# Start of the mLSTM scan on PE: the waits before the first key transposes

A Trainium2 kernel in raw Bass, reviewed for correctness before it was run.

## The reference

~~~python
import jax
import jax.numpy as jnp
from jax import lax
import numpy as np
D_MODEL = 1024
BATCH = 1
SEQ = 1024
DEPTH = 2
CTX_LEN = 256
GRID_W = 64
N_MIXERS = 2
EPS = 1e-6
N_MOD = 6
POOL_WINDOWS = (2, 4, 8, 16)
POOL_GROUPS = 4
POOL_GROUP_DIM = D_MODEL // POOL_GROUPS
MLSTM_HEADS = 8
MLSTM_V_DIM = D_MODEL // MLSTM_HEADS
MLSTM_QK_DIM = MLSTM_V_DIM // 2
MLSTM_QK_WIDTH = MLSTM_HEADS * MLSTM_QK_DIM
MLSTM_V_WIDTH = MLSTM_HEADS * MLSTM_V_DIM
MLSTM_IN_WIDTH = 2 * MLSTM_QK_WIDTH + 2 * MLSTM_V_WIDTH + 4 * MLSTM_HEADS
MLSTM_CHUNK = 64
D_FF = ((8 * D_MODEL // 3 + 255) // 256) * 256
CONV_K = 3
N_POOL_LAYERS = (DEPTH + 1) // 2
N_MLSTM_LAYERS = DEPTH // 2
kernel_name = 'hybrid_pool_mlstm_dit_block'
def _rms_norm(x, g):
    xf = x.astype(jnp.float32)
    y = xf * lax.rsqrt(jnp.mean(xf * xf, axis=-1, keepdims=True) + EPS)
    return (y * g.astype(jnp.float32)).astype(x.dtype)
def _modulation(cond, w, b):
    m = jax.nn.silu(cond) @ w + b
    return jnp.split(m[:, None, :], N_MOD, axis=-1)
def _modulate(h, g, shift, scale):
    return _rms_norm(h, g) * (1 + scale) + shift
def _dwconv_grid(x, w, b, grid):
    B, N, F = x.shape
    R, W = grid
    y = lax.conv_general_dilated(x.reshape(B, R, W, F), w.astype(x.dtype), (1, 1), 'SAME',
                                 dimension_numbers=('NHWC', 'HWIO', 'NHWC'), feature_group_count=F)
    return y.reshape(B, N, F) + b
def _pool_mixer(h, w_groups, scale, grid):
    B, N, D = h.shape
    R, W = grid
    hf = h.astype(jnp.float32).reshape(B, R, W, POOL_GROUPS, POOL_GROUP_DIM)
    csum = jnp.cumsum(hf, axis=2)
    csum = jnp.pad(csum, ((0, 0), (0, 0), (1, 0), (0, 0), (0, 0)))
    pos = np.arange(W)
    outs = []
    for gi, win in enumerate(POOL_WINDOWS):
        lo = np.clip(pos - win // 2, 0, W)
        hi = np.clip(pos - win // 2 + win, 0, W)
        inv_cnt = (1.0 / (hi - lo)).astype(np.float32)[:, None]
        cg = csum[:, :, :, gi]
        mean = (jnp.take(cg, hi, axis=2) - jnp.take(cg, lo, axis=2)) * inv_cnt
        outs.append(mean - hf[:, :, :, gi])
    y = jnp.stack(outs, axis=3).astype(h.dtype)
    y = jnp.einsum('brwgi,gio->brwgo', y, w_groups)
    return y.reshape(B, N, D) * scale
def _mlstm_inputs(h, w_in, b_gate, conv_w, conv_b, grid):
    B, N, _ = h.shape
    z = h @ w_in
    qk, v, o, gates = jnp.split(z, [2 * MLSTM_QK_WIDTH, 2 * MLSTM_QK_WIDTH + MLSTM_V_WIDTH,
                                    2 * MLSTM_QK_WIDTH + 2 * MLSTM_V_WIDTH], axis=-1)
    qk = jax.nn.silu(_dwconv_grid(qk, conv_w, conv_b, grid))
    q, k = jnp.split(qk, 2, axis=-1)
    def heads(a, d):
        return a.reshape(B, N, MLSTM_HEADS, d).transpose(0, 2, 1, 3).astype(jnp.float32)
    q = heads(q, MLSTM_QK_DIM)
    k = heads(k, MLSTM_QK_DIM) * (MLSTM_QK_DIM ** -0.5)
    v = heads(v, MLSTM_V_DIM)
    gates = (gates + b_gate).astype(jnp.float32).reshape(B, N, 4, MLSTM_HEADS).transpose(2, 0, 3, 1)
    return (q, k, v, o, gates[0], gates[1],
            jax.nn.log_sigmoid(gates[2]), jax.nn.log_sigmoid(gates[3]))
def _mlstm_chunkwise(q, k, v, ig, lf, state0, with_output):
    B, H, T, dk = q.shape
    dv = v.shape[-1]
    L = MLSTM_CHUNK
    nc = T // L
    q = q.reshape(B, H, nc, L, dk)
    k = k.reshape(B, H, nc, L, dk)
    v = v.reshape(B, H, nc, L, dv)
    ig = ig.reshape(B, H, nc, L)
    b = jnp.cumsum(lf.reshape(B, H, nc, L), axis=-1)
    b_last = b[..., -1]
    g = b_last[..., None] - b + ig
    g_max = jnp.max(g, axis=-1)
    w_end = jnp.exp(g - g_max[..., None])
    c_chunk = jnp.einsum('bhcsk,bhcsv,bhcs->bhckv', k, v, w_end)
    n_chunk = jnp.einsum('bhcsk,bhcs->bhck', k, w_end)
    def step(carry, xs):
        C, n, m = carry
        bl, gm, cc, ncnk = xs
        m_new = jnp.maximum(bl + m, gm)
        a = jnp.exp(bl + m - m_new)
        e = jnp.exp(gm - m_new)
        C_new = a[..., None, None] * C + e[..., None, None] * cc
        n_new = a[..., None] * n + e[..., None] * ncnk
        return (C_new, n_new, m_new), (C, n, m)
    xs = (jnp.moveaxis(b_last, -1, 0), jnp.moveaxis(g_max, -1, 0),
          jnp.moveaxis(c_chunk, 2, 0), jnp.moveaxis(n_chunk, 2, 0))
    state_f, (c_prev, n_prev, m_prev) = lax.scan(step, state0, xs)
    if not with_output:
        return None, state_f
    c_prev = jnp.moveaxis(c_prev, 0, 2)
    n_prev = jnp.moveaxis(n_prev, 0, 2)
    m_prev = jnp.moveaxis(m_prev, 0, -1)
    mask = np.tril(np.ones((L, L), dtype=bool))
    log_d = jnp.where(mask, b[..., :, None] - b[..., None, :] + ig[..., None, :], -jnp.inf)
    inter_log = b + m_prev[..., None]
    m_t = jnp.maximum(inter_log, jnp.max(log_d, axis=-1))
    d_w = jnp.exp(log_d - m_t[..., None])
    a_t = jnp.exp(inter_log - m_t)
    s = jnp.einsum('bhctk,bhcsk->bhcts', q, k) * d_w
    num = jnp.einsum('bhcts,bhcsv->bhctv', s, v) + a_t[..., None] * jnp.einsum('bhctk,bhckv->bhctv', q, c_prev)
    den = jnp.sum(s, axis=-1) + a_t * jnp.einsum('bhctk,bhck->bhct', q, n_prev)
    h = num / jnp.maximum(jnp.abs(den), jnp.exp(-m_t))[..., None]
    return h.reshape(B, H, T, dv), state_f
def _mlstm_mixer(h, w_in, b_gate, conv_w, conv_b, w_out, grid, state_f0, state_b0, with_output):
    q, k, v, o, ig_f, ig_b, lf_f, lf_b = _mlstm_inputs(h, w_in, b_gate, conv_w, conv_b, grid)
    h_f, st_f = _mlstm_chunkwise(q, k, v, ig_f, lf_f, state_f0, with_output)
    flip = lambda a: jnp.flip(a, axis=2)
    h_b, st_b = _mlstm_chunkwise(flip(q), flip(k), flip(v), flip(ig_b), flip(lf_b), state_b0, with_output)
    if not with_output:
        return None, st_f, st_b
    hs = h_f + flip(h_b)
    B, H, N, dv = hs.shape
    hs = hs.transpose(0, 2, 1, 3).reshape(B, N, H * dv).astype(h.dtype)
    return (jax.nn.sigmoid(o) * hs) @ w_out, st_f, st_b
def _zero_state(batch):
    return (jnp.zeros((batch, MLSTM_HEADS, MLSTM_QK_DIM, MLSTM_V_DIM), jnp.float32),
            jnp.zeros((batch, MLSTM_HEADS, MLSTM_QK_DIM), jnp.float32),
            jnp.zeros((batch, MLSTM_HEADS), jnp.float32))
def _conv_ffn(h, w_in, conv_w, conv_b, w_out, grid):
    u, g = jnp.split(h @ w_in, 2, axis=-1)
    g = _dwconv_grid(g, conv_w, conv_b, grid)
    return (jax.nn.silu(g) * u) @ w_out
def setup_inputs(seed: int = 0) -> dict:
    key = jax.random.key(seed)
    ks = jax.random.split(key, 20)
    nrm = jax.random.normal
    f32 = jnp.float32
    b_gate = jnp.concatenate([0.1 * nrm(ks[10], (N_MLSTM_LAYERS, 2 * MLSTM_HEADS), f32),
                              3.0 + 0.5 * nrm(ks[11], (N_MLSTM_LAYERS, 2 * MLSTM_HEADS), f32)], axis=-1)
    return {
        'x': nrm(ks[0], (BATCH, SEQ, D_MODEL), f32),
        'c': nrm(ks[1], (BATCH, D_MODEL), f32),
        'ctx': nrm(ks[2], (BATCH, CTX_LEN, D_MODEL), f32),
        'c_ctx': nrm(ks[3], (D_MODEL,), f32),
        'mod_w': nrm(ks[4], (DEPTH, D_MODEL, N_MOD * D_MODEL), f32) * D_MODEL ** -0.5,
        'mod_b': 0.02 * nrm(ks[5], (DEPTH, N_MOD * D_MODEL), f32),
        'norm_g': 1.0 + 0.05 * nrm(ks[6], (DEPTH, 4, D_MODEL), f32),
        'pool_w': nrm(ks[7], (N_POOL_LAYERS, POOL_GROUPS, POOL_GROUP_DIM, POOL_GROUP_DIM), f32) * POOL_GROUP_DIM ** -0.5,
        'pool_scale': 1.0 + 0.05 * nrm(ks[8], (N_POOL_LAYERS, D_MODEL), f32),
        'mlstm_w_in': nrm(ks[9], (N_MLSTM_LAYERS, D_MODEL, MLSTM_IN_WIDTH), f32) * D_MODEL ** -0.5,
        'mlstm_b_gate': b_gate,
        'mlstm_conv_w': nrm(ks[12], (N_MLSTM_LAYERS, CONV_K, CONV_K, 1, 2 * MLSTM_QK_WIDTH), f32) / CONV_K,
        'mlstm_conv_b': 0.02 * nrm(ks[13], (N_MLSTM_LAYERS, 2 * MLSTM_QK_WIDTH), f32),
        'mlstm_w_out': nrm(ks[14], (N_MLSTM_LAYERS, MLSTM_V_WIDTH, D_MODEL), f32) * MLSTM_V_WIDTH ** -0.5,
        'ffn_w_in': nrm(ks[15], (DEPTH, D_MODEL, 2 * D_FF), f32) * D_MODEL ** -0.5,
        'ffn_conv_w': nrm(ks[16], (DEPTH, CONV_K, CONV_K, 1, D_FF), f32) / CONV_K,
        'ffn_conv_b': 0.02 * nrm(ks[17], (DEPTH, D_FF), f32),
        'ffn_w_out': nrm(ks[18], (DEPTH, D_FF, D_MODEL), f32) * D_FF ** -0.5,
    }
def reference(x, c, ctx, c_ctx, mod_w, mod_b, norm_g, pool_w, pool_scale, mlstm_w_in, mlstm_b_gate,
              mlstm_conv_w, mlstm_conv_b, mlstm_w_out, ffn_w_in, ffn_conv_w, ffn_conv_b, ffn_w_out):
    B, N, _ = x.shape
    ROWS = N // GRID_W
    grid_x = (ROWS, GRID_W)
    grid_c = (1, ctx.shape[1])
    for i in range(DEPTH):
        last = i == DEPTH - 1
        j = i // N_MIXERS
        use_pool = i % N_MIXERS == 0
        ctx_out = not last
        ctx_read = ctx_out or not use_pool
        sh1, sc1, gt1, sh2, sc2, gt2 = _modulation(c, mod_w[i], mod_b[i])
        hx = _modulate(x, norm_g[i, 0], sh1, sc1)
        if ctx_read:
            csh1, csc1, cgt1, csh2, csc2, cgt2 = _modulation(c_ctx[None, :], mod_w[i], mod_b[i])
            hc = _modulate(ctx, norm_g[i, 0], csh1, csc1)
        if use_pool:
            yx = _pool_mixer(hx, pool_w[j], pool_scale[j], grid_x)
            yc = _pool_mixer(hc, pool_w[j], pool_scale[j], grid_c) if ctx_out else None
        else:
            z0 = _zero_state(B)
            yc, st_f, st_b = _mlstm_mixer(hc, mlstm_w_in[j], mlstm_b_gate[j], mlstm_conv_w[j], mlstm_conv_b[j],
                                          mlstm_w_out[j], grid_c, z0, z0, ctx_out)
            yx, _, _ = _mlstm_mixer(hx, mlstm_w_in[j], mlstm_b_gate[j], mlstm_conv_w[j], mlstm_conv_b[j],
                                    mlstm_w_out[j], grid_x, st_f, st_b, True)
        x = x + gt1 * _rms_norm(yx, norm_g[i, 1])
        fx = _conv_ffn(_modulate(x, norm_g[i, 2], sh2, sc2), ffn_w_in[i], ffn_conv_w[i], ffn_conv_b[i], ffn_w_out[i], grid_x)
        x = x + gt2 * _rms_norm(fx, norm_g[i, 3])
        if ctx_out:
            ctx = ctx + cgt1 * _rms_norm(yc, norm_g[i, 1])
            fc = _conv_ffn(_modulate(ctx, norm_g[i, 2], csh2, csc2), ffn_w_in[i], ffn_conv_w[i], ffn_conv_b[i], ffn_w_out[i], grid_c)
            ctx = ctx + cgt2 * _rms_norm(fc, norm_g[i, 3])
    return x
_drawn_inputs = setup_inputs
def setup_inputs(seed=0):
    import zlib
    import numpy as np
    out = dict(_drawn_inputs(seed))
    spreads = {}
    factors = {'ctx': 2.817, 'mlstm_conv_b': 5.006, 'ffn_conv_b': 5.22}
    for name, (base, spread) in spreads.items():
        noise = np.random.default_rng([zlib.crc32(name.encode()), seed]).standard_normal(out[name].shape)
        drawn = base * np.exp(spread * noise) if base else spread * noise
        out[name] = jnp.asarray(drawn.astype(out[name].dtype))
    for name, factor in factors.items():
        out[name] = (out[name] * factor).astype(out[name].dtype)
    return out
~~~

## The kernel before

This version failed with a data race:

~~~text
PsumBankConflict: PSUM bank conflict (core 0): PE WRITE(ps) and the earlier Activation READ(ps) both use PSUM bank 5, partitions 0-31, and nothing orders them: the earlier instruction is Activation instruction #672 and engine PE is only synchronized with Activation instructions through #671. Two engines may not access one 2048-byte PSUM bank within the same 32-partition quadrant at the same time, reads included and whether or not their bytes overlap (here partitions 0-127 on Activation and 0-127 on PE): the bank is one single-ported RAM per partition and the hardware does not arbitrate. On trn2 the NEFF runs to completion and NRT reports TRAINIUM_NC_ERROR_TYPE_PSUM_COLLISION (NRT_EXEC_COMPLETED_WITH_ERR, code 1004), a colliding read can return corrupted data and a colliding Activation or DVE write is mostly dropped; measured for every pairing of a PE write, an Activation read or write and a DVE read or write in one block, clean across quadrants and across banks. Order the two with a semaphore wait, or put them on different banks. (neuron-cc's scheduler fences such pairs, in a pass concourse does not run; Tile serializes the accesses to each PSUM bank.)
Prior Instruction I-9724 : ACT Activation wait:S[stage_out1]>=544 out=[dt.float32@stage_100_set+256:[[512, 128], [1, 256]]] in=[dt.float32@ps_set+2560:[[4096, 128], [1, 256]], 0, 1, 0] func=ActivationFunctionType.Sigmoid  update:S[stage_ready]++1
[cut]
~~~

Parts that the change does not touch are left out, as marked.

~~~python
from contextlib import ExitStack
import numpy as np
import concourse.bass as bass
from concourse import mybir
F32 = mybir.dt.float32
F32R = mybir.dt.float32r
ALU = mybir.AluOpType
ACT = mybir.ActivationFunctionType
P = 128
D = 1024
KT = D // P
TX = 1024
TC = 256
GRID = {"x": (16, 64), "c": (1, 256)}
TOK = {"x": TX, "c": TC}
DFF = 2816
FT = DFF // P
HEADS = 8
CH = 128
NCH = (TX + TC) // CH
EPS = 1e-6
WINDOWS = (2, 4, 8, 16)
PAD = 8
WT = 3072
CREDIT = 2
MASKED = -1e30
MODR = 24
MODW = 256
MSEQ = (("o", 0), ("qk", 0), ("o", 1), ("qk", 1), ("o", 2), ("qk", 2), ("v", 0), ("qk", 3), ("v", 1), ("v", 2), ("v", 3), ("o", 3))
T_GATE, T_SCAN = 7, 8
K_FFN0, K_FFNC, K_MIN, K_MOUT = 0, FT, 2 * FT, 2 * FT + len(MSEQ)
K_GATE = K_MIN + T_GATE
K_FFN1 = K_MOUT + 3
def out_index(K):
    return K if K < K_MIN else K_MIN if K == K_GATE else K - len(MSEQ) + 1
def out_turn(K):
    return K // 2 + 1 if K < K_MIN else K_MIN // 2 + 1 if K == K_GATE else K // 2 + 1 - (6, 5)[K % 2]
PM_MODB, PM_G, PM_PS, PM_MCV, PM_GB, PM_EPS = 0, 96, 160, 168, 248, 249
N_PRM = 250
# ... lines 40 to 64 left out
PASSES = [Pass(0, 0, K_FFN0, 0, 0),
          Pass(1, 1, K_FFN1, 2 * FT, FT + 3)]
K_ORDER = (4, 5, 6, 7, 0, 1, 2, 3)
POST_AT, PRE_AT = 3, 13
def build(nc, a):
    with ExitStack() as ctx:
        sems = {}
        def sem(name):
            if name not in sems:
                sems[name] = ctx.enter_context(nc.semaphore(name))
# ... lines 75 to 78 left out
        H_HI, H_LO, Y_AT, RAW, W_HI, W_LO, WORK = 0, 32768, 65536, 98304, 122880, 147456, 172032
        SMALL = WORK + 32768
# ... lines 81 to 129 left out
        NT = NCH * CH
        GA = W_HI
# ... lines 132 to 166 left out
        ps = ctx.enter_context(nc.psum_tensor("ps", [P, 8, 512], F32))
        def scratch(name, shape):
            return nc.dram_tensor(name, shape, F32, kind="Internal").ap()
# ... lines 170 to 221 left out
        sec_index = {u: i for i, u in enumerate(second)}
        evacs = []
        for t, (kind, i) in enumerate(MSEQ):
            if kind != "qk":
                evacs += [(t, kind, 256 * i, n) for n in range(2 if kind == "o" else 0, NCH)]
        evac_of = [[e for e, ev in enumerate(evacs) if ev[0] == t] for t in range(len(MSEQ))]
        run = [16 * ((len(evacs) + 1 - b) // 2) for b in range(2)]
        def evac_bank(e):
            return (2, 3, 0, 1)[e % 4] if e < 8 else 5 + e % 3
        def qk_bank(m):
            return 2 * ((m + 1) % 2)
        def in_use(K):
# ... lines 234 to 237 left out
            t = K - K_MIN
            if t < len(MSEQ):
                kind, i = MSEQ[t]
                if kind == "qk":
                    return [("qk_done", 2 * i + 2)] if i < 2 else [("kc_done", 2 * i - 2)]
                got = [("vo_done", evac_of[t][-1] + 1)]
                return got + ([("unit_done", len(units)), ("state_ready", 8 * len(units))] if t >= len(MSEQ) - 2 else [])
            return [("mo_part", 8 * (K - K_MOUT + 1))]
        block = ctx.enter_context(nc.Block())
        @block.sync
        def _(sp):
# ... lines 249 to 296 left out
            for j in range(2, FT):
                K = K_FFNC + j
# ... lines 299 to 306 left out
            for t in range(1, len(MSEQ) + 2):
                K = K_MIN + t
# ... lines 309 to 316 left out
            sp.wait_ge(sem("rows_out"), 80)
            sp.wait_ge(sem("vo_done"), evac_of[len(MSEQ) - 2][-1] + 1)
            for dr in range(2):
                for par in range(2):
# ... lines 321 to 326 left out
            for i in range(2):
                sp.wait_ge(sem(f"stage_out{i}"), run[i])
            sp.wait_ge(sem("vo_done"), len(evacs))
            sp.dma_start(masks[:], a["masks"]).then_inc(sem("mask_in"), 16)
            sp.wait_ge(sem("state_zero"), 2)
            for u, (dr, n) in enumerate(units):
# ... lines 333 to 348 left out
                if u in sec_index:
# ... lines 350 to 352 left out
                    sp.dma_start(och[:, i % 2, :], o_scr[n - 2]).then_inc(sem(f"o_in{i % 2}"), 16)
            tile(K_MOUT + 2, a["mlstm_w"][len(MSEQ) + 2], K_MOUT % 2)
            sp.wait_ge(sem("gated"), 8)
            load_mod(FT)
# ... lines 357 to 370 left out
        def _(pe):
# ... lines 372 to 494 left out
                    project_in(i * 2 + 1, 1, i * 2 + 1 if with_mod else None)
                    project_out(i * 2, 0)
                    project_in(i * 2 + 2, 0, i * 2 + 2 if with_mod else None)
                    project_out(i * 2 + 1, 1)
                project_in(FT - 1, 1, FT - 1 if with_mod else FT + 1)
                project_out(FT - 2, 0)
                if between is not None:
                    between()
                project_out(FT - 1, 1)
            def ctx_in(j, after=None):
                K = K_FFNC + j
                pe.wait_ge(sem("lo_in"), K + 1 + CREDIT)
                if j == 0:
                    pe.wait_ge(sem("hc_in"), 32)
                for part in range(2):
                    if j == 0:
                        pe.wait_ge(sem("tap_done"), 8 * FT)
                    else:
                        pe.wait_ge(sem("c_tap" if part == 0 else "c_prod"), 2 * j if part == 0 else j)
                    for k in range(KT):
                        ws = slice(1024 * part + P * k, 1024 * part + P * k + P)
                        mm = triple(ps[:, part, 0:TC], w_hi[:, K % 2, ws], w_lo[:, K % 2, ws],
                                    hc_hi[:, k, :], hc_lo[:, k, :], k == 0, k == KT - 1)
                        if k == KT - 1:
                            mm.then_inc(sem("c_g" if part == 0 else "w_in_used"), 1)
                        if after is not None:
                            after(8 * part + k)
            def ctx_out(j, after=None):
                K = K_FFNC + j
                pe.wait_ge(sem("c_alo"), j + 1)
                pe.wait_ge(sem("lo_out"), K + 1 + CREDIT)
                if j == 0:
                    pe.wait_ge(sem("y_added"), 8 * FT + 8)
                for d in range(KT):
                    ws = slice(2048 + P * d, 2048 + P * d + P)
                    out = ps[:, 4 + d // 2, TC * (d % 2):TC * (d % 2) + TC]
                    whi, wlo = w_hi[:, K % 2, ws], w_lo[:, K % 2, ws]
                    ahi, alo = ac_hi[:, j % 2, :], ac_lo[:, j % 2, :]
                    pe.matmul(out, whi, ahi, start=(j == 0 and d % 2 == 0), stop=False, skip_group_check=True)
                    pe.matmul(out, whi, alo, start=False, stop=False, skip_group_check=True)
                    mm = pe.matmul(out, wlo, ahi, start=False, stop=(j == FT - 1), skip_group_check=True)
                    if d == KT - 1:
                        mm.then_inc(sem("w_out_used"), 1)
                    if after is not None:
                        after(16 + d)
            def ctx_ffn():
                def first_sums(step):
                    if step % 3 == 1 and step // 3 < KT:
                        sums("x_ffn0", TX, step // 3, step // 3 + 1)
                ctx_in(1, first_sums)
                ctx_out(0, first_sums)
                for j in range(2, FT):
                    ctx_in(j)
                    if j == 2:
                        spread("x_ffn0", TX)
                    if POST_AT < j <= POST_AT + KT:
                        sums("x_pre1", TX, j - POST_AT - 1, j - POST_AT)
                    if j == PRE_AT - 1:
                        spread("x_pre1", TX)
                    ctx_out(j - 1)
            pe.wait_ge(sem("const_in"), 8 * 16)
            pe.wait_ge(sem("ones_ready"), 1)
            pe.wait_ge(sem("pick_ready"), 4)
            pe.wait_ge(sem("cpad_ready"), 1)
            norm("c_in", TC)
            sums("x_in", TX)
            mod_round(0, 0, 3)
            spread("x_in", TX)
            mod_round(0, 3)
            for g in range(4):
                mod_round(1, g, g + 1)
                mixer("c", g)
            sums("c_mix", TC)
            mod_round(1, 4, 5)
            mixer("x", 0)
            mod_round(1, 5, 6)
            mixer("x", 1)
            mod_round(1, 6)
            spread("c_mix", TC)
            mod_round(2, 0, 3)
            mixer("x", 2)
            mod_round(2, 3)
            norm("c_pre2", TC)
            mixer("x", 3)
            norm("x_mix", TX)
            norm("x_pre2", TX)
            p0, p1 = PASSES
            def first_of_ctx():
                ctx_in(0)
                pe.wait_ge(sem("mod1_done"), FT)
                pe.wait_ge(sem("a_done"), FT)
                mod_columns(True)
            ffn(p0, 8 * pres["x_pre2"], first_of_ctx)
            ctx_ffn()
            def m_weights(t):
                K = K_MIN + t
                pe.wait_ge(sem("lo_in"), K + 1 + CREDIT)
                def wcol(part, k, b, n):
                    return (w_hi if part == 0 else w_lo)[:, K % 2, 256 * k + P * b:256 * k + P * (b + n)]
                return wcol
            def vo_step(out, n, wcol, k, first, last):
                hi, lo, t0 = (hx_hi, hx_lo, (n - 2) * CH) if n >= 2 else (mc_hi, mc_lo, n * CH)
                pe.matmul(out, hi[:, k, t0:t0 + CH], wcol(0, k, 0, 2), start=first, stop=False)
                pe.matmul(out, hi[:, k, t0:t0 + CH], wcol(1, k, 0, 2), start=False, stop=False)
                return pe.matmul(out, lo[:, k, t0:t0 + CH], wcol(0, k, 0, 2), start=False, stop=last)
            def vo_out(e):
                return ps[:, evac_bank(e), 0:256]
            def vo_tile(t, behind_chunk=None):
                wcol = m_weights(t)
                for e in evac_of[t]:
                    n = evacs[e][3]
                    if e < 8:
                        if e < 4:
                            continue
                        pe.wait_ge(sem("stage_ready"), e - 3)
                    elif e < 11:
                        pe.wait_ge(sem("y_copied"), 4)
                    else:
                        pe.wait_ge(sem("stage_ready"), e - 2)
                    for k in range(KT):
                        mm = vo_step(vo_out(e), n, wcol, k, k == 0, k == KT - 1)
                    mm.then_inc(sem("vo_done"), 1)
                    if behind_chunk is not None and e == evac_of[t][3]:
                        behind_chunk()
            def first_chunks(i0, i1):
                wcol = m_weights(0)
                for i in range(i0, i1):
                    k = K_ORDER[i]
                    pe.wait_ge(sem("pre_lo"), 8 * pres["x_pre1"] + i + 1)
                    for e in range(4):
                        if i == 0 and e == 2:
                            pe.wait_ge(sem("c_prod"), FT)
                        mm = vo_step(vo_out(e), evacs[e][3], wcol, k, i == 0, i == KT - 1)
                        if i == KT - 1:
                            mm.then_inc(sem("vo_done"), 1)
            def qk_tile(t, norm_c=None):
                wcol = m_weights(t)
                for b in range(2):
                    m = 2 * MSEQ[t][1] + b
                    if m >= 2:
                        pe.wait_ge(sem("qtap_done"), 8 * (m - 1))
                    else:
                        pe.wait_ge(sem("stage_ready"), 6 + 2 * b)
                    for i in range(2 * KT):
                        c, k = i // KT, i % KT
                        mm = triple(ps[:, qk_bank(m) + c, :], wcol(0, k, b, 1), wcol(1, k, b, 1),
                                    hx_hi[:, k, 512 * c:512 * c + 512], hx_lo[:, k, 512 * c:512 * c + 512],
                                    k == 0, k == KT - 1)
                        if i == 2 * KT - 1:
                            mm.then_inc(sem("qk_done"), 1)
                        if norm_c is not None and b == 0 and 4 <= i < 4 + KT:
                            sums(norm_c, TC, i - 4, i - 3)
                        if norm_c is not None and b == 1 and i == KT:
                            spread(norm_c, TC)
                    if m >= 4:
                        if m == 4:
                            pe.wait_ge(sem("mc_split"), 1)
                        if m >= 5:
                            pe.wait_ge(sem("kctap_done"), 2 * (m - 4))
                        for k in range(KT):
                            mm = triple(ps[:, 4, 0:TC], wcol(0, k, b, 1), wcol(1, k, b, 1), mc_hi[:, k, :], mc_lo[:, k, :],
                                        k == 0, k == KT - 1)
                        mm.then_inc(sem("kc_done"), 1)
            def project_gates():
                s = K_GATE % 2
                pe.wait_ge(sem("lo_out"), out_index(K_GATE) + 1 + CREDIT)
                pe.wait_ge(sem("qtap_done"), 8 * 8)
                for part, (T, hi, lo) in enumerate(((512, hx_hi, hx_lo), (512, hx_hi, hx_lo), (TC, mc_hi, mc_lo))):
                    t0 = 512 if part == 1 else 0
                    for k in range(KT):
                        ws = slice(2048 + P * k, 2048 + P * k + P)
                        mm = triple(ps[:, part, 0:T], w_hi[:, s, ws], w_lo[:, s, ws],
                                    hi[:, k, t0:t0 + T], lo[:, k, t0:t0 + T], k == 0, k == KT - 1)
                mm.then_inc(sem("gates_done"), 1)
            def gate_columns():
                pe.wait_ge(sem("gates_ready"), 2)
                for n in range(NCH):
                    for i, name in enumerate(("gates", "logf", "gem")):
                        b = 3 * n + i
                        src = gk[name][0:64, n * CH:n * CH + CH] if n < 2 else gx[name][0:64, (n - 2) * CH:(n - 1) * CH]
                        mm = pe.transpose(ps[:, b // 8, 64 * (b % 8):64 * (b % 8) + 64], src, ident[0:64, 0:64])
                mm.then_inc(sem("gcols_done"), 1)
            first_chunks(0, 4)
            ctx_out(FT - 1)
            first_chunks(4, KT)
            for t, (kind, i) in enumerate(MSEQ):
                if kind == "qk":
                    qk_tile(t, {0: "c_ffn", 1: "c_pre1"}.get(i))
                else:
                    vo_tile(t, gate_columns if t == len(MSEQ) - 1 else None)
                if t == T_SCAN:
                    project_gates()
            def k_tile(n, pair):
                return k_x[:, pair, (n - 2) * CH:(n - 1) * CH] if n >= 2 else k_c[:, pair, n * CH:(n + 1) * CH]
            def front(u):
                dr, n = units[u]
                if u >= 1:
                    pe.wait_ge(sem("kw_ready"), u)
                else:
                    pe.wait_ge(sem("cols_ready"), 4)
                for pair in range(4):
                    mm = pe.transpose(ps[:, 5, P * pair:P * pair + P], k_tile(n, pair), ident[:])
                mm.then_inc(sem("kt_done"), 1)
                if n >= 2:
                    i = x_index[u]
                    done = sum(1 for v in second if v <= u - 3)
                    if i >= 1:
                        pe.wait_ge(sem("sd_ready"), i)
                    if done:
                        pe.wait_ge(sem("glo_ready"), done)
                    for pair in range(4):
                        for par in range(2):
                            r = slice(64 * par, 64 * par + 64)
                            t = slice((n - 2) * CH, (n - 1) * CH)
                            mm = pe.matmul(ps[:, par, P * pair:P * pair + P], k_x[r, pair, t], q_x[r, pair, t],
                                           start=True, stop=True)
                    mm.then_inc(sem("s_done"), 1)
            def back(u):
                dr, n = units[u]
                pe.wait_ge(sem(f"v_in{u % 2}"), 16 * (u // 2 + 1))
                if n >= 2:
                    i = x_index[u]
                    pe.wait_ge(sem("sd_ready"), i + 1)
                    pe.wait_ge(sem("qa_ready"), i + 1)
                    if i >= 1:
                        pe.wait_ge(sem("hs_ready"), i)
                    pe.wait_ge(sem("state_ready"), 8 * (u - 1))
                    for h in range(HEADS):
                        pair, par = h // 2, h % 2
                        out = ps[:, 2 + h // 3, (P + 1) * (h % 3):(P + 1) * (h % 3 + 1)]
                        pe.matmul(out, dmat[:, x_index[u] % 3, 4 * par + pair, :], vch[:, u % 2, h, :], start=True, stop=False)
                        mm = pe.matmul(out, qa[:, x_index[u] % 3, pair, :], state[:, dr, h, :], start=False, stop=True)
                    mm.then_inc(sem("num_done"), 1)
                pe.wait_ge(sem("kw_ready"), u + 1)
                if u >= 1:
                    pe.wait_ge(sem("state_ready"), 8 * u)
                for h in range(HEADS):
                    pair, par = h // 2, h % 2
                    out = ps[64 * par:64 * par + 64, 6 + pair // 3, (P + 1) * (pair % 3):(P + 1) * (pair % 3 + 1)]
                    mm = pe.matmul(out, kw[:, u % 2, 64 * h:64 * h + 64], vch[:, u % 2, h, :], start=True, stop=True)
                mm.then_inc(sem("unit_done"), 1)
            def turn(u):
                if u not in sec_index:
                    return
                i = sec_index[u]
                pe.wait_ge(sem("gated"), i + 1)
                pe.wait_ge(sem("sd_ready"), sum(1 for v in x_units if v <= u + 2))
                if i >= 1:
                    pe.wait_ge(sem("glo_ready"), i)
                for h in range(HEADS):
                    mm = pe.transpose(ps[:, h // 4, P * (h % 4):P * (h % 4) + P], tmp[:, i % 2, P * h:P * h + P], ident[:])
                mm.then_inc(sem("turned"), 1)
            front(0)
            for u in range(len(units)):
                if u + 1 < len(units):
                    front(u + 1)
                back(u)
                if u >= 1:
                    turn(u - 1)
            turn(len(units) - 1)
            pe.wait_ge(sem("glo_ready"), 8)
            for t in range(3):
                K = K_MOUT + t
                s = K % 2
                ks = range(3 * t, min(3 * t + 3, KT))
                pe.wait_ge(sem("lo_in"), K + 1 + CREDIT)
                pe.wait_ge(sem("lo_out"), K + 1 + CREDIT)
                for d in range(KT):
                    pe.wait_ge(sem("y_added"), 8 * (FT + t) + d + 7)
                    for c in range(2):
                        for k in ks:
                            ws = slice(1024 * (k - 3 * t) + P * d, 1024 * (k - 3 * t) + P * d + P)
                            gh, gl = g_hi[:, 4 * c:4 * c + 4, k, :], g_lo[:, 4 * c:4 * c + 4, k, :]
                            mm = triple(ps[:, 4 + 2 * (d % 2) + c, :], w_hi[:, s, ws], w_lo[:, s, ws], gh, gl,
                                        k == ks[0], k == ks[-1])
                    mm.then_inc(sem("mo_part"), 1)
            norm("x_mlstm", TX)
            norm("x_pre2b", TX)
            ffn(p1, 8 * pres["x_pre2b"])
            pe.wait_ge(sem("mod1_done"), MODR + 1)
            pe.wait_ge(sem("a_done"), 2 * FT)
            mod_columns(True)
            norm("x_out", TX)
        @block.scalar
        def _(act):
            own = [0]
            def chain(ins):
                own[0] += 1
                ins.then_inc(sem("act_own"), 1)
            def own_done():
                act.wait_ge(sem("act_own"), own[0])
            def square(key, T, k, src):
                act.wait_ge(sem("sq_used"), 8 * norms[key] + k + 1)
                act.activation(squares(key, k)[:, 0:T], src(k), ACT.Square).then_inc(sem("sq_ready"), 1)
            def deviation(key, T):
                N = norms[key]
                act.wait_ge(sem("sq_used"), 8 * N + 8 + CREDIT)
                act.activation(root_of(key)[:, 0:T // 4], ssq(key, T), ACT.Sqrt, bias=prmc(PM_EPS), scale=1.0 / D)\
                    .then_inc(sem("std_ready"), 1)
            def norm(key, T, src, ready):
                for k in range(KT):
                    ready(k)
                    square(key, T, k, src)
                deviation(key, T)
            def mod_round(r):
                act.wait_ge(sem("modw_used"), KT * (r + 1))
                if r >= 1:
                    act.wait_ge(sem("modcol_ready"), r)
                act.activation(modrow[:], ps[:, 0, :], ACT.Copy).then_inc(sem("modrow_ready"), 1)
                act.wait_ge(sem("modcol_ready"), r + 1)
                view = ps[:, 2, :].rearrange("p (b g x) -> p g b x", b=4, g=4)
                for s in range(2):
                    ins = act.activation(modt[:, s, 16 * r:16 * r + 16].rearrange("p (g b) -> p g b", b=4),
                                         view[:, :, :, s], ACT.Copy)
                ins.then_inc(sem("mod_done"), 1)
            def mixer(s, g):
                src, dst = (mix_in_x, mix_out_x) if s == "x" else (mix_in_c, mix_out_c)
                chunks, w = (2, 512) if s == "x" else (1, TC)
                first = KT if s == "x" else 0
                for k in (2 * g, 2 * g + 1):
                    act.wait_ge(sem("pooled"), first + k + 1)
                    act.activation(src[:, k, :], src[:, k, :], ACT.Copy, scale=derived(0, 0, s, k)).then_inc(sem("mix_in_ready"), 1)
                for i in range(2 * g * chunks, 2 * (g + 1) * chunks):
                    d, c = i // chunks, i % chunks
                    act.wait_ge(sem("mix_done"), first + i + 1)
                    act.activation(dst[:, d, c * w:c * w + w], ps[:, 4 + i % 2, 0:w], ACT.Copy, scale=prmc(PM_PS + d))\
                        .then_inc(sem("mix_out_ready"), 1)
            def norm_mix(s):
                dst, first, chunks = (mix_out_x, KT, 2) if s == "x" else (mix_out_c, 0, 1)
                norm(f"{s}_mix", TOK[s], lambda k: dst[:, k, :],
                     lambda k: act.wait_ge(sem("mix_out_ready"), first + chunks * (k + 1)))
            def norm_pre(key, s, src, post, dst=None, counter=None):
                def ready(k):
                    act.wait_ge(sem("post_done"), 8 * post + k + 1)
                    if dst is not None:
                        act.dma_start(dst[:, k, :], src[:, k, :]).then_inc(sem(counter), 16)
                norm(key, TOK[s], lambda k: src[:, k, :], ready)
            def pre_hi(key, s, layer, which, src, dst, k0=0, k1=KT):
                n = pres[key]
                for k in range(k0, k1):
                    act.wait_ge(sem("pre_t"), 8 * n + k + 1)
                    act.activation(dst[:, k, :], src[:, k, :], ACT.Identity, bias=shift(layer, which, s, k))\
                        .then_inc(sem("pre_hi"), 1)
            def hi_in(turn, used, slot):
                act.wait_ge(sem(f"raw_in{slot}"), turn)
                act.wait_ge(sem("w_in_used"), used)
                act.activation(w_hi[:, slot, 0:2048], raw[:, slot, 0:2048], ACT.Copy).then_inc(sem("hi_in"), 1)
            def hi_out(turn, used, slot):
                act.wait_ge(sem(f"raw_out{slot}"), turn)
                act.wait_ge(sem("w_out_used"), used)
                act.activation(w_hi[:, slot, 2048:WT], raw[:, slot, 2048:WT], ACT.Copy).then_inc(sem("hi_out"), 1)
            def hi_part(K, part):
                slot = K % 2
                act.wait_ge(sem(f"raw_{part}{slot}"), 16 * (K // 2 + 1 if part == "in" else out_turn(K)))
                held = [("w_out_used", 2 * FT + CREDIT)] if K == K_GATE and part == "out" else in_use(K - 2)
                for name, count in held:
                    if not (part == "in" and name == "w_out_used" or part == "out" and name == "w_in_used"):
                        act.wait_ge(sem(name), count)
                cs = slice(0, 2048) if part == "in" else slice(2048, WT)
                act.activation(w_hi[:, slot, cs], raw[:, slot, cs], ACT.Copy).then_inc(sem(f"hi_{part}"), 1)
            def hi_tile(K):
                hi_part(K, "in")
                hi_part(K, "out")
            def mod_columns(c):
                return act.activation(modt[:].rearrange("p s (c b) -> p s c b", b=2)[:, :, c + MODR, :],
                                      ps[:, 3, MODW:MODW + 4].rearrange("p (b x) -> p x b", x=2), ACT.Copy)
            def ffn(p):
                def mod_rows(c):
                    alone = isinstance(c, int) and c in (0, FT)
                    if alone:
                        act.wait_ge(sem("modw1_used"), c + 1)
                    else:
                        act.wait_ge(sem("modcol1_ready"), c)
                    ins = act.activation(modrow1[:], ps[:, 3, 0:MODW], ACT.Copy)
                    if not alone:
                        ins = mod_columns(c - 1)
                    ins.then_inc(sem("mod1_done"), 1)
                def tile(j, par, last=False, mod_round_of=None):
                    act.wait_ge(sem("g_done"), j + (p.n0 + 1))
                    if not (isinstance(j, int) and j + p.n0 == 0):
                        act.wait_ge(sem("a_done"), j + p.n0)
                    cv = fcv[:, j + p.layer * FT, :] if not isinstance(j, int) else fcv[:, p.layer * FT + j, :]
                    act.activation(acc[:, 0:p.T], bank(0, p.T), ACT.Identity, bias=cv[:, 9:10], scale=cv[:, 4:5])\
                        .then_inc(sem("acc_ready"), 1)
                    if mod_round_of is not None:
                        mod_rows(mod_round_of)
                    s = (p.k0 + par + 1) % 2
                    c = (p.k0 + par + 1) // 2 + 1
                    turn = (j - par) * 8 + 16 * c if not isinstance(j, int) else 16 * ((p.k0 + j + 1) // 2 + 1)
                    if not last:
                        hi_in(turn, j + (p.j0 + 2), s)
                    act.wait_ge(sem("tap_done"), j * 8 + (p.tap0 + 8))
                    act.activation(acc[:, 0:p.T], acc[:, 0:p.T], ACT.Silu).then_inc(sem("silu_done"), 1)
                    act.wait_ge(sem("a_done"), j + (p.n0 + 1))
                    act.wait_ge(sem("w_out_used"), j + (p.j0 + 1))
                    act.activation(a_hi[:, par, :], prod[:, par, :], ACT.Copy).then_inc(sem("a_hi_ready"), 1)
                    if not last:
                        hi_out(turn - 16 * p.index * (6, 5)[s], j + (p.j0 + 2), s)
                with_mod = p.index == 0
                tile(0, 0, mod_round_of=0 if with_mod else FT)
                with act.Fori(0, FT // 2 - 1) as i:
# ... lines 896 to 915 left out
            def ctx_ffn():
                for j in range(FT):
                    K = K_FFNC + j
# ... lines 919 to 1022 left out
            def evac(e):
                _, kind, c0, n = evacs[e]
                act.wait_ge(sem("vo_done"), e + 1)
                if e >= 2:
                    act.wait_ge(sem(f"stage_out{e % 2}"), 16 * (e // 2))
                act.activation(stage[:, e % 2, :], ps[:, evac_bank(e), 0:256], ACT.Copy if kind == "v" else ACT.Sigmoid)\
                    .then_inc(sem("stage_ready"), 1)
                act.wait_ge(sem("stage_ready"), e + 1)
                dst = v_scr[n] if kind == "v" else o_scr[n - 2]
                act.dma_start(dst[:, c0:c0 + 256], stage[:, e % 2, :]).then_inc(sem(f"stage_out{e % 2}"), 16)
# ... lines 1033 to 1067 left out
            for t, (kind, i) in enumerate(MSEQ):
                if t != 1 and t != 3 and t < len(MSEQ) - 1:
                    hi_part(K_MIN + t + 1, "in")
                    if K_MIN + t + 1 == K_GATE:
# ... lines 1072 to 1083 left out
                elif t == 0:
                    evac_tile(t, (3,), y_copies)
                elif t == len(MSEQ) - 1:
                    evac_tile(t, (4,), gate_columns)
                else:
# ... lines 1089 to 1102 left out
                    else:
                        evac_tile(t)
                    if t == len(MSEQ) - 2:
                        exp_gates()
            def turned(u):
# ... lines 1108 to 1115 left out
            decay(0)
            for u in range(len(units)):
                if u + 1 < len(units):
                    decay(u + 1)
                if u >= 1:
                    turned(u - 1)
            turned(len(units) - 1)
            for t in range(3):
                hi_tile(K_MOUT + t)
# ... lines 1125 to 1133 left out
        def _(dve):
# ... lines 1135 to 1141 left out
            def root(key, T):
                N = norms[key]
# ... lines 1144 to 1151 left out
            def pool(s, src, dst, k0=0, k1=KT):
                T = TOK[s]
                R, W = GRID[s]
# ... lines 1155 to 1455 left out
            dve.wait_ge(sem("rows_out"), 80)
            dve.wait_ge(sem("vo_done"), len(evacs))
            dve.memset(state[:], 0.0).then_inc(sem("state_zero"), 1)
            dve.memset(vch[:, :, :, P:P + 1], 1.0).then_inc(sem("state_zero"), 1)
# ... lines 1460 to 1528 left out
            front(0)
            for u in range(len(units)):
                if u + 1 < len(units):
                    front(u + 1)
                back(u)
                if u >= 1:
                    turned(u - 1)
            turned(len(units) - 1)
            for t in range(3):
                lo_tile(K_MOUT + t)
# ... lines 1539 to 1551 left out
        def _(pool):
# ... lines 1553 to 1596 left out
            pool.tensor_tensor(mc_lo[:], y_c[:], mc_hi[:].bitcast(F32), ALU.subtract).then_inc(sem("mc_split"), 1)
            for t in range(6, len(MSEQ)):
                lo_tile(K_MIN + t)
            for u, (dr, n) in enumerate(units):
                if n >= 2:
# ... lines 1602 to 1607 left out
                    pool.tensor_tensor(qa[:, x_index[u] % 3], qa[:, x_index[u] % 3], q_x[:, :, (n - 2) * CH:(n - 1) * CH], ALU.mult)\
                        .then_inc(sem("qa_ready"), 1)
                for v in ([u - 2] if u < len(units) - 1 else [u - 2, u - 1, u]):
                    if v in sec_index:
                        i = sec_index[v]
# ... lines 1613 to 1623 left out
_INS = ["x", "ctx", "ccol", "prm", "fcv", "ident", "fold", "inv_x", "inv_c", "pool_w", "modw", "modw1", "ffn_w", "mlstm_w", "masks"]
def lay_out(x, c, ctx, c_ctx, mod_w, mod_b, norm_g, pool_w, pool_scale, mlstm_w_in, mlstm_b_gate,
# ... lines 1626 to 1645 left out
    a["fold"] = np.ascontiguousarray(np.tile(np.eye(32, 2, dtype=f), (4, 1)))
# ... lines 1647 to 1675 left out
def kernel(**inputs):
# ... lines 1677 to 1680 left out
    args = {n: nc.dram_tensor(f"in_{n}", arrays[n].shape, F32, kind="ExternalInput").ap() for n in _INS}
    args["out"] = nc.dram_tensor("out_x", (P, KT, TX), F32, kind="ExternalOutput").ap()
# ... lines 1683 to 1687 left out
~~~

## The change

The mLSTM scan begins with `front(0)`, where PE transposes the first chunk's keys into PSUM bank 5. The v/o projections just before it rotate through banks 5, 6 and 7 and are emptied by the scalar engine. The change makes PE also wait until every projection chunk has been copied to `stage`, so that the transposes enter a bank that no other engine is still reading.

~~~diff
--- before.py
+++ after.py
@@ -691,8 +691,9 @@
                 if u >= 1:
                     pe.wait_ge(sem("kw_ready"), u)
                 else:
                     pe.wait_ge(sem("cols_ready"), 4)
+                    pe.wait_ge(sem("stage_ready"), len(evacs))
                 for pair in range(4):
                     mm = pe.transpose(ps[:, 5, P * pair:P * pair + P], k_tile(n, pair), ident[:])
                 mm.then_inc(sem("kt_done"), 1)
                 if n >= 2:
~~~

## The check

The check is the build for the chip, then a run in the instruction-level simulator with its race detector on. The run must end, and the outputs must be finite and agree with the reference within bounds. The ways it can end:

A. it passes
B. a data race: two accesses to the same memory (SBUF, PSUM or DRAM) that nothing orders, a PSUM bank conflict among them
C. a semaphore race: a wait that different increments can meet, or an increment or clear that is not ordered with a wait and can change what the wait sees
D. deadlock or hang: instructions wait on each other for ever, whether the build finds the cycle, the simulator stops, or the run times out
E. NaN or inf turns up in an output or on the way
F. wrong values: finite, but they differ from the reference by more than the check allows
G. a read of memory that was never written or still holds another tile's data, or an access out of bounds
H. the build refuses the kernel: no space, an operand or instruction that the hardware rules do not allow, or a check of the builder such as low-precision accumulation
I. the chip stops the program with an error

## The review, before the run

**The reported conflict.** `evacs` has 4 "o" tiles of 8 chunks and 4 "v" tiles of 10, so `len(evacs)` is 72. From e = 8 on, `evac_bank(e)` is `5 + e % 3`. The last tile covers e = 64..71, in banks 6, 7, 5, 6, 7, 5, 6, 7.

The tool names a Sigmoid read behind `stage_out1 >= 544`. Since 16 * (e // 2) = 544 with e odd, this is e = 69, in bank 5. PE's last wait in `vo_tile` is `stage_ready >= e - 2` at e = 71, which is 69 and covers only evacuations 0..68. `cols_ready >= 4` does not help, because Act runs `gate_columns` behind chunk index 4 of that tile (e = 68). The old gap is therefore exactly e = 69.

**Does the new wait close it?** Each `evac(e)` increments `stage_ready` once, on the reading activation itself, so the increment means that read is complete. Count 70 would be enough for bank 5. Count 72 also covers e = 70 and 71 in banks 6 and 7.

**Can 72 be reached?** SP already waits for `run[i]` = 16 * 36 on both `stage_out` semaphores, so all 72 evacuations must happen. By `front(0)` PE has issued every `vo_done` and `gcols_done`. Act finishes the last `evac_tile` before `decay(0)`. The remaining Act evacuations need only `vo_done` and their own stage DMAs, nothing from `front(0)`, so no cycle appears.

In the code shown, `stage_ready` has one producing engine, in order. Act's own wait of `e + 1` agrees with one increment per evacuation, so no semaphore race is visible.

**Bank 5 later.** For u >= 1, `front(u)` waits `kw_ready >= u`, so unit u-1's transposed keys have been consumed.

**Banks 0 and 1.**
- Gate columns fill banks 0..3 with 30 transposes of 64 columns, and `cols_ready` precedes the scan.
- S writes wait `sd_ready >= i` and `glo_ready` for second units v <= u-3. This matches the program order `front(u+1)`, `back(u)`, `turn(u-1)`.
- `turn(u)` waits for `sd_ready` of all x units up to u+2, which are exactly the fronts already issued.

**Banks 2 to 4.**
- The numerators wait `hs_ready >= i`.
- The first use of bank 4 follows the last kc tap. Only Act and DVE can read PSUM there besides PE's own writes. The new wait covers Act's earlier reads; DVE's are covered if the hidden scan semaphores are DVE's, which looks likely.

**Banks 6 and 7.**
- `back(0)` waits `v_in0`, whose load is behind SP's `stage_out` waits, so it was already ordered.
- Later units wait `state_ready >= 8 * u`.

**After the scan.** The output projection writes banks 4..7.
- `glo_ready >= 8` covers the gated heads, and `kw_ready >= 20` in the last `back` covers bank 5.
- Final state reads are ordered through the weights: `in_use` for the last two tiles includes `state_ready >= 8 * len(units)`, and `lo_in` should follow.
- `y_added >= 8 * (FT + t) + d + 7` is the correct two-set rotation above a base of 8 * FT + 8.

**Pipeline deadlock.** Pool makes qa for u before gating u-2. Act runs `decay(u)` before `turned(u-2)`. PE runs `back(u-1)` before `turn(u-2)`. The visible orders agree.

**SBUF reuse.** The masks load and the `state` and `vch` memsets wait for all 72 `vo_done`, so projection operands are no longer read. No address, shape or arithmetic changes, and numerics are untouched.

**Least trust.** The earlier run stopped at the first scan transpose, so it says nothing about what follows: the hidden Act, DVE and Pool halves of the scan and the second FFN pass. A second unordered access could hide there. The visible waits are consistent and only stricter than before.

Chances: A 74%, B 12%, C 2%, D 4%, E 1%, F 4%, G 1%, H 1%, I 1%.

Forecast: A.

## The result

The version deadlocked.

~~~text
DeadlockException: Deadlock detected!
simulate(): machine quiescent with 11 timeline(s) still parked — deadlock:
  core 0 I-11895: parked on SemWait { wait: SyncWait { sync_type: semaphore, id: 144, ant_name: Some("mo_part"), wait_mode: sem_ge_imm, wait_value: Some(1), wait_reg: None }, receive_overhead_ns: 11 }
  core 0 I-12719: parked on SemWait { wait: SyncWait { sync_type: semaphore, id: 197, ant_name: Some("hi_in"), wait_mode: sem_ge_imm, wait_value: Some(59), wait_reg: None }, receive_overhead_ns: 35 }
  core 0 I-12721: parked on DeviceAcquire { device: Engine { engine: Pool, component: WAIT_STAGE }, role: OTHER, parts: DeviceParts { mask: 65535, mode: 0 } }
  core 0 I-12723: parked on DeviceAcquire { device: Engine { engine: Pool, component: WAIT_STAGE }, role: OTHER, parts: DeviceParts { mask: 65535, mode: 0 } }
  core 0 I-12725: parked on DeviceAcquire { device: Engine { engine: Pool, component: WAIT_STAGE }, role: OTHER, parts: DeviceParts { mask: 65535, mode: 0 } }
  core 0 I-12727: parked on DeviceAcquire { device: Engine { engine: Pool, component: WAIT_STAGE }, role: OTHER, parts: DeviceParts { mask: 65535, mode: 0 } }
  core 0 I-12729: parked on DeviceAcquire { device: Engine { engine: Pool, component: WAIT_STAGE }, role: OTHER, parts: DeviceParts { mask: 65535, mode: 0 } }
  core 0 I-550: parked on SemWait { wait: SyncWait { sync_type: semaphore, id: 112, ant_name: Some("lo_out"), wait_mode: sem_ge_imm, wait_value: Some(49), wait_reg: None }, receive_overhead_ns: 0 }
  core 0 I-7046: parked on SemWait { wait: SyncWait { sync_type: semaphore, id: 112, ant_name: Some("lo_out"), wait_mode: sem_ge_imm, wait_value: Some(59), wait_reg: None }, receive_overhead_ns: 12 }
  core 0 I-9808: parked on SemWait { wait: SyncWait { sync_type: semaphore, id: 144, ant_name: Some("mo_part"), wait_mode: sem_ge_imm, wait_value: Some(8), wait_reg: None }, receive_overhead_ns: 8 }
  core 0 I-9810: parked on DeviceAcquire { device: Engine { engine: Activation, component: WAIT_STAGE }, role: OTHER, parts: DeviceParts { mask: 65535, mode: 0 } }
  Core 0: PE waits for DVE, DVE waits for PE.
  The program has branches, so an instruction said to be still to come may never run.
  Core 0: PE is stuck at I-7046 (EventSemaphore, just before kernel.py:373): lo_out (Sem112) is 48 and must be >= 59. DVE I-11919 (TensorTensor, kernel.py:1228) would add 1, but comes 16 instructions after I-11895, where DVE is stuck; 5 more instructions would add to it.
[cut]
~~~

## The repair

A later version passed the same check. Against the failing version:

~~~diff
--- before.py
+++ after.py
@@ -516,19 +516,19 @@
                         mm = triple(ps[:, part, 0:TC], w_hi[:, K % 2, ws], w_lo[:, K % 2, ws],
                                     hc_hi[:, k, :], hc_lo[:, k, :], k == 0, k == KT - 1)
                         if k == KT - 1:
                             mm.then_inc(sem("c_g" if part == 0 else "w_in_used"), 1)
                         if after is not None:
                             after(8 * part + k)
             def ctx_out(j, after=None):
                 K = K_FFNC + j
                 pe.wait_ge(sem("c_alo"), j + 1)
-                pe.wait_ge(sem("lo_out"), K + 1 + CREDIT)
+                pe.wait_ge(sem("lo_out"), out_index(K) + 1 + CREDIT)
                 if j == 0:
                     pe.wait_ge(sem("y_added"), 8 * FT + 8)
                 for d in range(KT):
                     ws = slice(2048 + P * d, 2048 + P * d + P)
                     out = ps[:, 4 + d // 2, TC * (d % 2):TC * (d % 2) + TC]
                     whi, wlo = w_hi[:, K % 2, ws], w_lo[:, K % 2, ws]
                     ahi, alo = ac_hi[:, j % 2, :], ac_lo[:, j % 2, :]
                     pe.matmul(out, whi, ahi, start=(j == 0 and d % 2 == 0), stop=False, skip_group_check=True)
                     pe.matmul(out, whi, alo, start=False, stop=False, skip_group_check=True)
@@ -753,19 +753,19 @@
                 if u >= 1:
                     turn(u - 1)
             turn(len(units) - 1)
             pe.wait_ge(sem("glo_ready"), 8)
             for t in range(3):
                 K = K_MOUT + t
                 s = K % 2
                 ks = range(3 * t, min(3 * t + 3, KT))
                 pe.wait_ge(sem("lo_in"), K + 1 + CREDIT)
-                pe.wait_ge(sem("lo_out"), K + 1 + CREDIT)
+                pe.wait_ge(sem("lo_out"), out_index(K) + 1 + CREDIT)
                 for d in range(KT):
                     pe.wait_ge(sem("y_added"), 8 * (FT + t) + d + 7)
                     for c in range(2):
                         for k in ks:
                             ws = slice(1024 * (k - 3 * t) + P * d, 1024 * (k - 3 * t) + P * d + P)
                             gh, gl = g_hi[:, 4 * c:4 * c + 4, k, :], g_lo[:, 4 * c:4 * c + 4, k, :]
                             mm = triple(ps[:, 4 + 2 * (d % 2) + c, :], w_hi[:, s, ws], w_lo[:, s, ws], gh, gl,
                                         k == ks[0], k == ks[-1])
                     mm.then_inc(sem("mo_part"), 1)
~~~

## Which parts matter

Each of these was run through the same check:

- only the part of the repair at lines 525 to 525 (from `pe.wait_ge(sem("lo_out"), K + 1 + CREDIT)`) of the failing version: deadlocked, as before
- only the part of the repair at lines 762 to 762 (from `pe.wait_ge(sem("lo_out"), K + 1 + CREDIT)`) of the failing version: passed the check

## Why

**The added line did its work.** `pe.wait_ge(sem("stage_ready"), len(evacs))` sits in `front(0)`. PE passed it, ran the whole scan and stopped after it, so that wait was met and the bank 5 conflict did not return. The repair leaves the line in place and passes.

**The fault** is older. It stands in PE's output projection, after the scan:

`pe.wait_ge(sem("lo_out"), K + 1 + CREDIT)`

`lo_out` counts the out parts of weight tiles (columns 2048 and up) whose low half is ready. Not every tile has one. `out_index` states the numbering: with `FT` = 22 and 12 entries in `MSEQ`, `K_MIN` is 44, `K_GATE` is 51 and `K_MOUT` is 56. Of the 12 mLSTM input tiles only `K_GATE` has an out part, with index 44. From `K_MOUT` on the index is K - 11.

**Arithmetic.** At t = 0, K is 56:
- The line asks for 56 + 1 + 2 = 59.
- The true need is `out_index(56) + 1 + CREDIT` = 45 + 1 + 2 = 48.

The tool reports `lo_out (Sem112) is 48 and must be >= 59`. So the tile PE wants is already split, and PE asks for 11 more. The `lo_in` wait just above uses the same formula and is right, because every tile has an in part.

**The circle.**
- PE, in code order: `glo_ready`, then `lo_in`, then `lo_out` at I-7046. Only after these come the matmuls that increment `mo_part`. PE stops before the first one.
- DVE stands at I-11895, waiting for `mo_part` >= 1. Its next addition to `lo_out`, I-11919, comes 16 instructions later in its own stream.

So PE waits for additions that lie behind a DVE wait, and that wait needs PE's first projection result.

This is not merely a late signal. Eleven more out parts means tiles 57 and 58 and nine tiles of the second FFN pass, which needs this projection's output.

Act is caught behind the same point. `hi_part` for tile 58 takes `in_use(56)`, which is `mo_part` >= 8, and I-9808 waits for that value.

**Why it showed only now.** The line was already in the version before. That run ended earlier in PE's stream, at the start of the scan.

**The repair.** The second hunk, failing-version line 762, changes the wait to `out_index(K) + 1 + CREDIT`: 48, 49 and 50 for the three tiles. Run alone, it passed. It cures the fault rather than hiding it. At t = 0 and 1 the third k reads columns from 2048 on, so the wait is needed, and 48 is the count that covers tile 56.

The first hunk, line 525 in `ctx_out`, has nothing to do with it. There K runs from 22 to 43, below `K_MIN`, so `out_index(K)` equals K and no number changes. Run alone, it deadlocked as before.

**Not settled.** Apart from the `lo_tile(K_MOUT + t)` call, the DVE lines around the projection are left out, so its order rests on the tool message. The engine of I-550 (`lo_out` >= 49) is not named. Whether 70 instead of 72 in the added `stage_ready` wait would also pass was not run.

## On a chip

Yes: the chip would hang too, since nothing can raise `lo_out` to 59 while PE and DVE hold each other, and the run would end in an execution timeout. This rests on the code's counts and on the Trainium skill's page "Debugging Trainium Hangs", which names an unsatisfiable set of semaphore waits as a cause of hangs; no chip run is shown.

## The review in hindsight

The review was right about the change: 72 evacuations, e = 69 as the conflicting read, and no cycle through `front(0)`. It went wrong after the scan.

Its section on the output projection checks banks, `glo_ready`, `kw_ready` and `y_added`, and says "`lo_in` should follow". It never works out the `lo_out` wait on the next printed line. The "Pipeline deadlock" paragraph treats only the scan's order: Pool's `qa` and gating, and `decay`, `turned`, `back` and `turn`. The closing claim, "The visible waits are consistent and only stricter than before", therefore assumed that the weight counters agreed.

Printed code contradicted it. `out_index` subtracts `len(MSEQ) - 1` = 11 from K_MOUT on. `project_gates` in the same PE block waits `out_index(K_GATE) + 1 + CREDIT`. `out_turn` also takes 6 or 5 turns off. Putting K = 56 into both forms gives 59 against 48.

The review did say that the earlier run proved nothing beyond the scan's start, which is where the fault lay. But it placed the danger in the hidden halves, while the faulty line was printed, and it gave D 4%.

## What to carry to other kernels

When a fix lets a kernel run past its first failure, check everything after that point as new code, because the earlier run never reached it. Where a counter skips some tiles, find the function that maps tile number to count and check that every wait on that counter agrees with it. Put numbers in at the first tile past the gap: before the gap both forms agree, as in `ctx_out`, so that the wrong one works there.
